# A change to a kernel

A Trainium2 kernel in raw Bass. Each change is traced through the code before it is run; then its result is given, and at the end why.

## The inputs

From the reference program:

~~~python
D_MODEL = 1024
BATCH = 1
SEQ = 512
DEPTH = 2
N_EVEN = (DEPTH + 1) // 2
N_ODD = DEPTH // 2
GDN_HEAD_DIM = 128
GDN_WIDTH = D_MODEL // 2
GDN_HEADS = GDN_WIDTH // GDN_HEAD_DIM
CONV_K = 4
CHUNK = 64
S5_WIDTH = D_MODEL - GDN_WIDTH
S5_GROUP = 16
S5_GROUPS = S5_WIDTH // S5_GROUP
S5_STATE = 64
SB_HEAD_DIM = 128
SB_HEADS = D_MODEL // SB_HEAD_DIM
QBLOCK = 128
FFN_HIDDEN = -(-8 * D_MODEL // (3 * 256)) * 256
EVEN_IN = 4 * GDN_WIDTH + 2 * GDN_HEADS + S5_WIDTH
NORM_EPS = 1e-6
kernel_name = "hybrid_gdn_s5_stickbreak_adaln"
~~~

The reference program's inputs, by name, type and shape:

~~~text
x: float32 [1, 512, 1024]
c: float32 [1, 1024]
ada_w: float32 [2, 1024, 6144]
ada_b: float32 [2, 6144]
norm_mix_w: float32 [2, 1024]
norm_ffn_w: float32 [2, 1024]
ffn_w_in: float32 [2, 1024, 5632]
ffn_w_out: float32 [2, 2816, 1024]
hy_w_in: float32 [1, 1024, 2568]
hy_conv_w: float32 [1, 4, 1536]
hy_a_log: float32 [1, 4]
hy_dt_bias: float32 [1, 4]
hy_head_norm_w: float32 [1, 128]
s5_lam_re: float32 [1, 32, 64]
s5_lam_im: float32 [1, 32, 64]
s5_log_dt: float32 [1, 32]
s5_b_re: float32 [1, 32, 64, 16]
s5_b_im: float32 [1, 32, 64, 16]
s5_c_re: float32 [1, 32, 16, 64]
s5_c_im: float32 [1, 32, 16, 64]
s5_d: float32 [1, 512]
s5_glu_w: float32 [1, 512, 512]
s5_glu_b: float32 [1, 512]
hy_w_out: float32 [1, 1024, 1024]
sb_w_in: float32 [1, 1024, 3072]
sb_w_out: float32 [1, 1024, 1024]
final_norm_w: float32 [1024]
~~~

## The kernel

This version passes the check below. Parts that the changes do not touch are left out, as marked.

~~~python
from contextlib import ExitStack
import numpy as np
import concourse.bass as bass
from concourse import mybir
F32 = mybir.dt.float32
F32R = mybir.dt.float32r
I32 = mybir.dt.int32
ALU = mybir.AluOpType
ACT = mybir.ActivationFunctionType
AX = mybir.AxisListType
P = 128
T = 512
D = 1024
KT = D // P
TT = T // P
# ... lines 16 to 20 left out
G, GH, GP = 32, 16, 64
PAIRS = G // 2
SC = 8
NC = T // SC
HALVES = (12, 10)
FT = sum(HALVES)
B_U, B_QKV, B_Z, B_GLU, B_OUT0, B_FF0 = 0, 4, 16, 20, 24, 32
# ... lines 28 to 49 left out
def trunk(nc, x, c, ada_w, ada_b, norm_mix_w, norm_ffn_w, ffn_w_in, ffn_w_out, hy_w_in, hy_conv_w,
# ... lines 51 to 54 left out
    with ctx:
        base = -(-nc.sbuf_base // 64) * 64
        def at(name, offset, shape, dt=F32):
            return nc.alloc_sbuf_tensor_at(name, shape, dt, offset=base + round(offset * KB))
# ... lines 59 to 62 left out
        hn_hi = at("hn_hi", 64, [P, KT, T], F32R)
        hn_lo = at("hn_lo", 80, [P, KT, T], F32R)
        ff_hi = at("ff_hi", 96, [P, 12, T], F32R)
        ff_lo = at("ff_lo", 120, [P, 12, T], F32R)
# ... lines 67 to 75 stand in the diff
        bb_re, bb_im = (at(n, 117 + i, [P, PAIRS, GH]) for i, n in enumerate(("bb_re", "bb_im")))
        w_ba = at("w_ba", 119, [P, KT, 8])
        w_ba_hi, w_ba_lo = at("w_ba_hi", 119.25, [P, KT, 8], F32R), at("w_ba_lo", 119.5, [P, KT, 8], F32R)
        u_perm = at("u_perm", 96, [P, 4, SC, NC])
        v_re = at("v_re", 120, [P, PAIRS, SC + 1, GH])
        v_im = at("v_im", 129, [P, PAIRS, SC + 1, GH])
# ... lines 82 to 88 left out
        v_t = at("v_t", 154, [P, PAIRS // 2, SC + 1, GH])
        wt_t = at("wt_t", 186, [P, 1024])
        turn_sin, turn_cos = at("turn_sin", 170, [P, PAIRS, NC]), at("turn_cos", 198.5, [P, PAIRS, NC])
        turn_t = at("turn_t", 202.5, [P, PAIRS, 32])
        scan_a, scan_b = at("scan_a", 178, [P, PAIRS, NC]), at("scan_b", 182, [P, PAIRS, NC])
        pw_re, pw_im = (at(n, 176.25 + 0.5625 * i, [P, SC + 1, PAIRS])
# ... lines 95 to 126 left out
        def small(name, shape, dt=F32):
# ... lines 128 to 130 left out
        ident, ones, triu, tril, below = (small(n, [P, P])
# ... lines 132 to 134 left out
        tmp = [small(f"tmp{i}", [P, T]) for i in range(2)]
        S = at("S", 194.5, [P, NH, P])
        sq = small("sq", [P, T])
        sq_sum = small("sq_sum", [P, T])
# ... lines 139 to 141 left out
        vb = small("vb", [P, 97])
        ada_bias = small("ada_bias", [P, 96])
        mod = small("mod", [P, 96])
        c_col, c_act = small("c_col", [P, 8]), small("c_act", [P, 8])
        n_scale = small("n_scale", [P, KT])
        cst = small("cst", [P, 2])
        ss, rstd = small("ss", [P, TT]), small("rstd", [P, TT])
# ... lines 149 to 155 left out
        turn_n, turn_m = small("turn_n", [P, 2, PAIRS]), small("turn_m", [P, 2, PAIRS])
        decay = small("decay", [P, PAIRS])
        lam = small("lam", [P, 12, PAIRS])
# ... lines 159 to 161 left out
        EPS_C, ONE_C = cst[:, 0:1], cst[:, 1:2]
        CONV, NMIX, NFFN, NFIN, S5D, GLUB, HNW = 0, 48, 64, 80, 88, 92, 96
        banks = ctx.enter_context(nc.psum_tensor("banks", [P, 8, T], F32))
        bank = [banks[:, i, :] for i in range(8)]
# ... lines 166 to 168 left out
        def sem(name):
            return ctx.enter_context(nc.semaphore(name))
# ... lines 171 to 173 left out
        x_in, vec_in, c_in, lam_in, bc_in, gdn_in = (sem(n) for n in (
            "x_loaded", "vectors_loaded", "c_loaded", "lambda_loaded", "b_and_c_loaded",
            "gdn_vectors_loaded"))
# ... lines 177 to 182 stand in the diff
        ada1_ld = [sem(f"ada1_loaded{s}") for s in range(2)]
        ada_used, mod_sum, mod_done = sem("ada_tiles_used"), sem("mod_summed"), sem("mod_ready")
        sq_done, sq_added, ss_done = sem("squares_ready"), sem("squares_added"), sem("mean_square_ready")
        sd_done, diag_done, rb_done = sem("norm_root_ready"), sem("norm_diag_ready"), sem("norm_rows_ready")
        h_scaled, hi_norm, hn_done = sem("h_scaled"), sem("hn_hi_done"), sem("hn_done")
        dve_step, act_step, pool_step = sem("dve_steps"), sem("act_steps"), sem("pool_steps")
        dt_done, lam_exp, lam_trig = (sem(n) for n in ("dt_ready", "lambda_angles", "lambda_trig"))
        lam_t, pw_done, c_t, c_done, bb_done, v_done, wt_done, wt_t_done, w_done = (sem(n) for n in (
# ... lines 191 to 220 left out
            "sb_scores_done", "sb_scores_copied", "sb_exp", "sb_softplus"))
        sb_spe, sb_hi, sb_lo, sb_c, sb_w, sb_p, sb_o, sbo_hi, sbo_done = (sem(n) for n in (
# ... lines 223 to 229 stand in the diff
        out_done, out_added = sem("even_last_heads_projected"), sem("last_heads_added")
        fin_t, fin_copied, out_sem = sem("output_turned"), sem("output_copied"), sem("output_stored")
# ... lines 232 to 255 left out
        def _(sp):
            def load_slot(n, s, views, first=False):
                if not first:
                    sp.wait_ge(lo_done, n - 1)
                for dst, src in views:
                    sp.dma_start(dst, src).then_inc(raw_in[s], 16)
            def cols(wt, col, k=KT, width=256):
                def views(s):
                    half = k // 2
                    dst = raw[s][:, 0:k * width].rearrange("p (k m) -> p k m", k=k)
                    src = wt[:, bass.ds(col, width)].rearrange("(k p) m -> p k m", p=P)
                    return [(dst[:, 0:half, :], src[:, 0:half, :]), (dst[:, half:k, :], src[:, half:k, :])]
                return views
            def ada0_tile(part, t):
                n = 8 * part + t
                if n >= 18:
                    sp.wait_ge(ada_used, n - 1)
                src = ada_w[0].rearrange("(p t) n -> p t n", t=8)[:, t, part * D:(part + 1) * D]
                sp.dma_start(ada0_in[n % 2][:, :], src).then_inc(ada0_ld[n % 2], 16)
            x_rows = x[0].rearrange("(t p) d -> p t d", p=P)
            for t in range(TT):
                sp.dma_start(x_tok[:, t, :], x_rows[:, t, :]).then_inc(x_in, 16)
            w = hy_w_in[0]
            U0 = 4 * W + 2 * NH
            for g in range(8):
                rows = ada_w[0].rearrange("(p t) n -> p t n", t=8)[:, 2 * (g % 4):2 * (g % 4) + 2, :]
                sp.dma_start(ada_first[g // 2][:, 2 * (g % 2):2 * (g % 2) + 2, :],
                             rows[:, :, (g // 4) * D:(g // 4 + 1) * D]).then_inc(first_ld[g], 16)
# ... lines 284 to 292 left out
            for n in range(4, 6):
                load_slot(n, n % 2, cols(w, 256 * (n - 2))(n % 2))
            sp.wait_ge(u_out, 64)
            sp.wait_ge(v_done, 1)
# ... lines 297 to 308 stand in the diff
            for part in range(2, 5):
                for t in range(8):
                    ada0_tile(part, t)
# ... lines 312 to 314 left out
            for i in range(SC):
                if i == 0:
                    sp.wait_ge(y_done, 4)
                sp.dma_start(y_dram[i].rearrange("(g h) c -> h g c", h=GH),
                             u_rows[i * GH:(i + 1) * GH, :, :]).then_inc(y_out, 16)
# ... lines 320 to 330 left out
            def ffn(layer, slot):
                first = 0
                for half, n_f in enumerate(HALVES):
                    def in_slots(i):
                        for s in range(2):
                            sp.wait_ge(lo_done, slot + 2 * i + s - 1)
                            dst = raw[s][:, :].rearrange("p (k two m) -> p k two m", k=KT, two=2)
# ... lines 338 to 374 left out
        def _(pe):
# ... lines 376 to 379 left out
            def gemm(b, s, j, rhs_hi, rhs_lo, k_tiles=KT, width=256, units=1, last_tile=None):
                mh = whi[s][:, 0:k_tiles * width].rearrange("p (k m) -> p k m", k=k_tiles)
                ml = wlo[s][:, 0:k_tiles * width].rearrange("p (k m) -> p k m", k=k_tiles)
                c0, c1 = j * P, (j + 1) * P
# ... lines 384 to 391 left out
            def four_blocks(slot, unit, rhs_hi, rhs_lo, k_tiles=KT, first=False):
                for s in range(2):
                    slot_ready(slot + s)
                    for j in range(2):
                        r = 2 * s + j
                        if not first:
                            pe.wait_ge(block_free, unit + r - 3)
                        gemm(r, s, j, rhs_hi, rhs_lo, k_tiles)
# ... lines 400 to 412 left out
            def norm(n, mods=()):
                def mod_columns(part):
                    for k in range(KT):
                        last = pe.matmul(bank[3][:, 8 * part + k:8 * part + k + 1],
                                         ada1_acc[:, (part % 3) * D + k * P:(part % 3) * D + (k + 1) * P],
                                         ones[:, 0:1], start=True, stop=True)
                    return last
                pe.wait_ge(sq_added, 8 * (n + 1))
                for c_ in range(TT):
                    last = pe.matmul(bank[6][:, c_:c_ + 1], sq_sum[:, c_ * P:(c_ + 1) * P],
                                     ones[:, 0:1], start=True, stop=True)
                last.then_inc(ss_done, 1)
                if mods:
                    pe.wait_ge(ada_used, 64)
                    mod_columns(mods[0])
                pe.wait_ge(diag_done, n + 1)
                pe.matmul(bank[6][:, :], ones[:, :], diag[:, :, :].rearrange("p c i -> p (c i)"),
                          start=True, stop=True).then_inc(rb_done, 1)
                for part in mods[1:]:
                    last = mod_columns(part)
                if mods:
                    last.then_inc(mod_sum, 1)
            def mod_parts(part, accs, n_used):
                for n, acc in enumerate(accs):
                    pe.wait_ge(ada_used, n_used[n])
# ... lines 438 to 447 left out
            pe.wait_ge(x_in, 16 * TT)
            for k in range(KT):
                b = k % 4
                if k >= 4:
                    pe.wait_ge(x_done, k - 3)
# ... lines 453 to 456 left out
                if k == 3:
                    pe.wait_ge(lam_exp, 1)
                    pe.wait_ge(c_raw_in, 16 * 4)
                    for part in range(2):
                        for q in range(4):
                            last = pe.transpose(bank[4 + part][:, q * P:(q + 1) * P], c_raw[:, part, q, :],
                                                ident[:, :])
                    last.then_inc(c_t, 1)
# ... lines 465 to 473 stand in the diff
            for k in range(KT):
                last = pass3(bank[5][0:8, :], w_ba_hi[:, k, :], w_ba_lo[:, k, :], hn_hi[:, k, :],
                             hn_lo[:, k, :], k == 0, k == KT - 1)
            last.then_inc(ba_rows, 1)
            slot_ready(1)
            for j in range(2):
                gemm(2 + j, 1, j, hn_hi, hn_lo)
            pe.wait_ge(ba_copied, 1)
            pe.wait_ge(mod_done, 1)
            for t in range(TT):
                last = pe.transpose(bank[7][:, 300 + 8 * t:308 + 8 * t], ba_row[:, t * P:(t + 1) * P],
# ... lines 485 to 490 stand in the diff
                b = 4 + q % 3
                if q >= 3:
                    pe.wait_ge(k_done, q - 2)
                i0, par = 4 * (q // 2), q % 2
                rows = slice(64 * par, 64 * par + 64)
# ... lines 496 to 520 left out
            pe.wait_ge(u_in, 16 * SC)
            for part in range(2):
                for hb in range(2):
                    b = 4 + 2 * part + hb
                    for r in range(8):
# ... lines 526 to 536 stand in the diff
                    pe.wait_ge(block_free, B_Z + 2 * s + j - 3)
                    gemm(2 * s + j, s, j, hn_hi, hn_lo)
            pe.wait_ge(p_done, 4)
            pe.wait_ge(scan_done, 1)
            pe.wait_ge(m_done, 16 * (SC - 1))
            for q in range(4):
                if q == 3:
                    mod_parts(2, ada0_acc, (24, 32))
                    pe.wait_ge(mod_done, 2)
                par, i0 = q // 2, 8 * (q % 2)
# ... lines 547 to 887 left out
        def _(act):
            count = [0]
            def step(ins):
                count[0] += 1
                ins.then_inc(act_step, 1)
                act.wait_ge(act_step, count[0])
            def norm_root(n):
                act.wait_ge(ss_done, n + 1)
                act.activation(rstd[:, :], bank[6][:, 0:TT], ACT.Sqrt, bias=EPS_C, scale=1.0 / D)\
                   .then_inc(sd_done, 1)
# ... lines 898 to 905 left out
            act.activation(lam_raw[:, 2, :].rearrange("i (two p) -> i two p", two=2),
                           lam_raw[:, 3, 0:2].unsqueeze(2).to_broadcast([16, 2, GP]), ACT.Exp).then_inc(dt_done, 1)
            for part, src in enumerate((s5_c_re, s5_c_im)):
                rows = src[0].rearrange("(q g) h p -> (g h) q p", q=4)
                for two in range(2):
                    act.dma_start(c_raw[:, part, :, 64 * two:64 * two + 64], rows).then_inc(c_raw_in, 16)
# ... lines 912 to 926 left out
            def c_parts():
                act.wait_ge(c_t, 1)
                for par in range(2):
                    rows = slice(64 * par, 64 * par + 64)
                    for dst, b, scale in ((c_re, 4, 1.0), (nc_re, 4, -1.0), (nc_im, 5, -1.0)):
                        src = bank[b].rearrange("p (i two h) -> p i two h", two=2, h=GH)[rows, :, par, :]
                        last = act.activation(dst[rows, :, :], src, ACT.Copy, scale=scale)
                last.then_inc(c_done, 1)
# ... lines 935 to 949 stand in the diff
                act.wait_ge(raw_in[s], raw_value(n))
                if not first:
                    act.wait_ge(block_done, 2 * (n - 1))
                act.activation(whi[s][:, 0:width], raw[s][:, 0:width], ACT.Copy).then_inc(hi_done, 1)
            def hi_at(n0, i, per, s, width=2048):
                act.wait_ge(raw_in[s], 32 * (n0 // 2 + 1) + 16 * per * i)
                act.wait_ge(block_done, 2 * (n0 - 1) + 2 * per * i)
                act.activation(whi[s][:, 0:width], raw[s][:, 0:width], ACT.Copy).then_inc(hi_done, 1)
            def raw_value(n):
                return 32 * (n // 2 + 1)
            def norm_hi(n, shift, tiles=range(KT)):
                for k in tiles:
                    act.wait_ge(h_scaled, 8 * n + k + 1)
                    act.activation(hn_hi[:, k, :], tmp[k % 2][:, :], ACT.Identity,
                                   bias=mod[:, shift + k:shift + k + 1]).then_inc(hi_norm, 1)
            def norm(n, shift):
                norm_root(n)
                norm_hi(n, shift)
            def square(value, n, m, i=None):
                at_ = m if i is None else m + 4 * i
                act.wait_ge(block_free, value)
# ... lines 971 to 977 stand in the diff
            act.wait_ge(gdn_in, 32)
            act.activation(neg_a[:, :], neg_a[:, :], ACT.Exp).then_inc(neg_a_done, 1)
            for r in range(4):
                act.wait_ge(block_done, B_U + r + 1)
                act.activation(u_perm[:, r, :, :], perm(bank[r]), ACT.Copy).then_inc(block_free, 1)
                if r % 2:
                    hi(2 + r // 2, r // 2)
            def qkv(i):
                def tap(r):
                    act.wait_ge(block_done, B_QKV + 4 * i + r + 1)
                    if i == 0 and r == 0:
                        act.wait_ge(u_out, 64)
                    w3 = vb[:, CONV + 36 + r + 4 * i:CONV + 37 + r + 4 * i]
                    act.activation(conv[:, i, r, :], bank[r], ACT.Identity, scale=w3).then_inc(conv_tap, 1)
                def silu(r):
                    act.wait_ge(block_free, B_QKV + 4 * i + r + 1)
                    act.activation(conv[:, i, r, :], conv[:, i, r, :], ACT.Silu).then_inc(silu_done, 1)
                tap(0)
                tap(1)
                silu(0)
                hi_at(4, i, 2, 0)
                tap(2)
                silu(1)
                tap(3)
                silu(2)
                hi_at(5, i, 2, 1)
# ... lines 1004 to 1009 stand in the diff
            act.activation(beta[:, :, :], ba[:, :, 0:NH], ACT.Sigmoid).then_inc(beta_done, 1)
# ... lines 1011 to 1018 left out
            act.activation(k_fac[:, :, :], k_fac[:, :, :], ACT.Exp)
# ... lines 1020 to 1026 stand in the diff
                act.wait_ge(p_sum, q + 1)
                dst = (s_re, s_im)[q // 2]
# ... lines 1029 to 1035 stand in the diff
                    act.wait_ge(block_done, B_Z + r + 1)
                    act.activation(z_act[:, r, :], bank[r], ACT.Silu).then_inc(block_free, 1)
                hi(10 + s, s, 1024)
            for q in range(4):
                act.wait_ge(y_sum, q + 1)
                act.activation(u_pair[:, 8 * (q % 2):8 * (q % 2) + 8, q // 2, :], bank[4 + q].rearrange("p (g c) -> p g c", c=NC),
                               ACT.Copy).then_inc(y_done, 1)
            z_silu(0)
            z_silu(1)
            def drain(name, hd, dst, func=ACT.Copy):
# ... lines 1046 to 1049 left out
            for hd in range(NH):
                for w_, name in enumerate(("q", "k")):
                    q, b, _ = gp(name, hd)
                    act.wait_ge(gdn_done, q + 1)
                    if hd > 0:
                        act.wait_ge(qk_red, 2 * hd - 1 + w_)
                    act.activation(tmp[w_][:, :], bank[b], ACT.Square).then_inc(qk_sq, 1)
                    drain(name, hd, (q_tok, k_tok)[w_])
                drain("v", hd, v_tok)
            act.wait_ge(qk_red, 2 * NH)
            act.activation(qk_rn[:, :, :, :], qk_ss[:, :, :, :], ACT.Sqrt, bias=EPS_C).then_inc(qk_root, 1)
# ... lines 1061 to 1073 left out
            for r in range(4):
# ... lines 1075 to 1077 left out
                act.activation(tmp[r % 2][:, :], bank[r], ACT.Sigmoid,
                               bias=vb[:, GLUB + r:GLUB + r + 1]).then_inc(block_free, 1)
# ... lines 1080 to 1152 left out
            def projected(p_, m):
# ... lines 1154 to 1156 left out
                if kind < 2:
                    act.activation(sb_qk[:, kind, n + j, :], bank[b], ACT.Copy,
                                   scale=float(P) ** -0.5 if kind == 0 else 1.0).then_inc(block_free, 1)
# ... lines 1160 to 1222 left out
            for m in range(KT):
# ... lines 1224 to 1227 left out
                act.wait_ge(sq_added, 8 * 3 + m)
                act.activation(sq[:, :], h[:, m, :], ACT.Square).then_inc(sq_done, 1)
# ... lines 1230 to 1234 left out
            act.activation(rstd[:, :], ss[:, :], ACT.Sqrt, bias=EPS_C, scale=1.0 / D).then_inc(sd_done, 1)
            act.wait_ge(fin_rstd, 1)
            act.activation(out_tok[:, 3, :], out_tok[:, 3, :], ACT.Copy, scale=rstd[:, 3:4]).then_inc(tok_act, 1)
        @block.vector
        def _(dve):
            count = [0]
            def step(ins):
                count[0] += 1
                ins.then_inc(dve_step, 1)
# ... lines 1244 to 1251 stand in the diff
            step(dve.tensor_copy(lam[:, 0:3, :], bank[5][:, 0:48].rearrange("p (n i) -> p n i", n=3)))
            step(TTO(L(3), L(1), L(2), MUL))
            step(TTO(L(2), L(0), L(2), MUL))
            step(TS(L(2), L(2), -87.0, 87.0, MAX, MIN))
# ... lines 1256 to 1274 left out
            TS(L(7), L(7), -PI_BELOW, PI_BELOW, MAX, MIN).then_inc(lam_exp, 1)
# ... lines 1276 to 1308 left out
            def ada0_tile(part, t):
                n = 8 * part + t
                acc = ada0_acc[part % 2]
                if n == 0:
                    dve.wait_ge(c_ready, 1)
                if t == 0 and part % 2 == 0 and part > 0:
                    dve.wait_ge(mod_sum, part // 2)
                if n < 16:
                    dve.wait_ge(first_ld[n // 2], 16)
                    src = ada_first[n // 4][:, n % 4, :]
                else:
                    dve.wait_ge(ada0_ld[n % 2], 16 * (n // 2 - 7))
                    src = ada0_in[n % 2][:, :]
                if t == 0:
                    TS(acc[:, :], src, c_act[:, t:t + 1], None, MUL).then_inc(ada_used, 1)
                else:
                    dve.wait_ge(ada_used, n)
                    STT(acc[:, :], src, c_act[:, t:t + 1], acc[:, :], MUL, ADD)\
                        .then_inc(ada_used, 1)
            def mod_parts(n, part, parts=2):
# ... lines 1329 to 1331 left out
                TTO(mod[:, c_], bank[b][:, c_], ada_bias[:, c_], ADD).then_inc(mod_done, 1)
            def add_square(n, k):
                dve.wait_ge(sq_done if n else x_done, (8 * (n - 1) + k + 1) if n else k + 1)
                TTO(sq_sum[:, :], sq_sum[:, :], sq[:, :], ADD).then_inc(sq_added, 1)
# ... lines 1336 to 1343 left out
            def norm_diag(n):
                dve.wait_ge(sd_done, n + 1)
                step(dve.reciprocal(rstd[:, :], rstd[:, :]))
                TTO(diag[:, :, :], ident[:, :].unsqueeze(1).to_broadcast([P, TT, P]), bc(rstd[:, :], P), MUL)\
                    .then_inc(diag_done, 1)
            def norm_apply(n, scale_w, shift, slot=None):
                dve.wait_ge(mod_done, (1, 3, 4, 5)[n])
                step(STT(n_scale[:, :], mod[:, shift + 8:shift + 16], 1.0, vb[:, scale_w:scale_w + 8],
                         ADD, MUL))
                if slot is not None:
                    lo_half(slot, 0)
                dve.wait_ge(rb_done, n + 1)
                def scaled(k):
                    if k >= 2:
                        dve.wait_ge(hn_done, 8 * n + k - 1)
                    STT(tmp[k % 2][:, :], h[:, k, :], n_scale[:, k:k + 1], bank[6], MUL, MUL)\
                        .then_inc(h_scaled, 1)
                def rest(k):
                    dve.wait_ge(hi_norm, 8 * n + k + 1)
                    STT(hn_lo[:, k, :], tmp[k % 2][:, :], mod[:, shift + k:shift + k + 1],
                        hn_hi[:, k, :].bitcast(F32), ADD, SUB).then_inc(hn_done, 1)
                for k in range(KT):
                    scaled(k)
# ... lines 1367 to 1381 stand in the diff
            dve.tensor_copy(vb[:, :], bank[7][:, 192:289]).then_inc(vec_ready, 1)
            dve.wait_ge(pw_done, 1)
            dve.wait_ge(bc_in, 16 * 4)
            f_re = f_co[:, 0, :].unsqueeze(2).to_broadcast([P, PAIRS, GH])
# ... lines 1386 to 1389 left out
            step(TTO(bb_re[:, :, :], bb_re[:, :, :], t0, SUB))
            step(TTO(t0, b_re[:, :, :], f_im, MUL))
            step(TTO(bb_im[:, :, :], b_im[:, :, :], f_re, MUL))
# ... lines 1393 to 1406 stand in the diff
            def w_rows(part, half):
                a_, b_, dst, op = ((pr, pi, wt_re, SUB), (pi, pr, wt_im, ADD))[part]
                ii = slice(8 * half, 8 * half + 8)
                def b4(x_):
                    return x_[:, ii, :].unsqueeze(2).to_broadcast([P, 8, SC, GH])
                def p4(x_):
                    return x_[:, ii, :].unsqueeze(3).to_broadcast([P, 8, SC, GH])
                d_ = dst[:, ii, :, :]
                t_ = wt_t[:, :].rearrange("p (i j h) -> p i j h", i=8, j=SC)
                step(TTO(t_, b4(bb_im), p4(b_), MUL))
                step(TTO(d_, b4(bb_re), p4(a_), MUL))
                last = TTO(d_, d_, t_, op)
                if half:
# ... lines 1420 to 1429 stand in the diff
            dve.wait_ge(neg_a_done, 1)
            a4 = ba[:, :, NH:2 * NH]
            step(TTO(a4, a4, dt_b[:, :].unsqueeze(1).to_broadcast([P, TT, NH]), ADD))
            step(TS(g_t[0][:, :, :], a4, -1.0, None, MUL))
            TTO(g_t[0][:, :, :], g_t[0][:, :, :], a4, MAX).then_inc(g_abs, 1)
            def states_turned(at_):
                c_, s_ = turn_cos[:, :, :], turn_sin[:, :, :]
                re, im, a, b = s_re[:, :, :], s_im[:, :, :], scan_a[:, :, :], scan_b[:, :, :]
                def scans(dst, src, lo_):
                    for i in range(lo_, lo_ + 8):
                        last = dve.tensor_tensor_scan(dst[:, i, :], decay[:, i:i + 1].to_broadcast([P, NC]),
                                                      src[:, i, :], 0.0, MUL, ADD)
# ... lines 1442 to 1448 stand in the diff
                    step(TTO(a, a, b, ADD))
                elif at_ == 2:
                    step(TTO(b, re, s_, MUL))
                    step(TTO(re, im, c_, MUL))
                elif at_ == 3:
                    step(TTO(im, re, b, SUB))
                    scans(s_re, scan_a, 0)
                elif at_ == 4:
                    scans(s_re, scan_a, 8)
                elif at_ == 5:
                    scans(scan_b, s_im, 0)
                elif at_ == 6:
                    scans(scan_b, s_im, 8)
                elif at_ == 7:
                    step(TTO(a, b, s_, MUL))
                    step(TTO(im, b, c_, MUL))
                elif at_ == 8:
                    step(TTO(b, re, s_, MUL))
                    step(TTO(im, im, b, ADD))
                elif at_ == 9:
# ... lines 1469 to 1475 stand in the diff
                    w_ = CONV + 12 * (3 - s) + 4 * i + r
                    d_ = conv[:, i, r, s:T]
                    last = STT(d_, bank[r][:, 0:T - s], vb[:, w_:w_ + 1], d_, MUL, ADD)
                    if s < 3:
                        step(last)
                last.then_inc(block_free, 1)
                if r == 1:
# ... lines 1483 to 1494 stand in the diff
                neg_a[:, :].unsqueeze(1).to_broadcast([P, TT, NH]), MUL, MUL).then_inc(g_done, 1)
            dve.wait_ge(gc_sum, 1)
            step(dve.tensor_copy(gc[:, :, :], bank[7][:, 340:356].rearrange("p (c n) -> p c n", c=TT)))
# ... lines 1498 to 1510 stand in the diff
            mod_parts(1, 2)
            for part in range(4, 6):
                for t in range(8):
                    ada0_tile(part, t)
# ... lines 1515 to 1527 left out
            for hd in range(NH):
                for w_ in range(2):
                    dve.wait_ge(qk_sq, 2 * hd + w_ + 1)
# ... lines 1531 to 1774 left out
        def _(pool):
            count = [0]
            def step(ins):
                count[0] += 1
                ins.then_inc(pool_step, 1)
                pool.wait_ge(pool_step, count[0])
            MUL, ADD, SUB = ALU.mult, ALU.add, ALU.subtract
# ... lines 1782 to 1788 left out
            select(ident[:, :], [[-1, P]], 0, 1, ALU.not_equal, 1.0).then_inc(consts, 1)
# ... lines 1790 to 1804 left out
            pool.memset(pw_im[:, 0, :], 0.0).then_inc(pw0_done, 1)
            pool.wait_ge(pw0_done, 1)
            for par in range(2):
                rows = slice(64 * par, 64 * par + 64)
                for dst, src in ((b_re, s5_b_re), (b_im, s5_b_im)):
                    pool.dma_start(dst[rows, :, :], src[0].rearrange("(i two) p h -> two p i h", two=2)[par])\
                        .then_inc(bc_in, 16)
            pool.dma_start(w_ba[:, :, :], hy_w_in[0][:, 4 * W:4 * W + 8].rearrange("(k p) n -> p k n", p=P))\
                .then_inc(ba_in, 16)
# ... lines 1814 to 1878 stand in the diff
                pool.tensor_tensor(kd_tok[:, hd, :, :], k_tok[:, hd, :, :], bc(k_fac[:, :, hd], P), MUL)\
# ... lines 1880 to 1888 left out
            for hd in range(NH):
# ... lines 1890 to 1893 left out
                pool.tensor_tensor(DaT[:, hd, :, :], LT[:, hd, :, :],
                                   bd16[:, :].unsqueeze(1).to_broadcast([P, TT, P]), MUL).then_inc(dat_done, 1)
            for half in range(2):
                with pool.Fori(1, 5) as i:
                    for s in range(2):
                        pool.wait_ge(ada_used, 45 + 8 * half + s + 2 * i)
# ... lines 1900 to 1921 left out
~~~

## The check

Each version is built for the chip and then run in the instruction-level simulator with its race detector on. The run must end, and the outputs must be finite and agree with the reference within bounds. A version can fail by a data race, a semaphore race, a deadlock, NaN or inf, wrong values, a read of memory that it has not written, or a refusal by the build. The simulator fills memory that was never written with NaN and refuses most reads of bytes that still belong to an earlier tile. The race detector takes semaphore waits and drains, with what follows from them, as order. Queue order serves between TensorE's matmuls and transposes, except in the row-tile case below; on another engine it does not order a compute instruction's write after an earlier compute instruction's read, whatever the distance. It also counts as data races, when nothing orders them, two engines on one PSUM bank and 32-partition quadrant, reads included; two matmuls from different row tiles of one tiling mode into one bank and quadrant; and two Pool instructions in which different Q7 cores both read or both write the same 16 partitions, the cores being counted from each operand's start partition. A wait on an engine's compute instruction covers its earlier compute instructions. Most reads of SBUF or PSUM bytes last written under another tensor's name are refused, padding included.

## Change 1, to the kernel above

~~~diff
--- before.py
+++ after.py
@@ -67,9 +67,11 @@
         ada1_in = [at(f"ada1_in{s}", 144 + 12 * s, [P, 3072]) for s in range(2)]
         ada1_acc = at("ada1_acc", 168, [P, 3072])
         x_tok = at("x_tok", 64, [P, TT, D])
+        x_sq = at("x_sq", 154, [P, TT, D])
+        x_n = at("x_n", 120, [P, KT, T])
         lam_raw = at("lam_raw", 182, [16, 4, P])
         ada_first = [at(f"ada_first{g}", o, [P, 4, D]) for g, o in enumerate((48, 96, 138, 80))]
-        w_in = at("w_in", 104, [P, 2, PAIRS, P])
+        w_in = [at(f"w_in{n}", o, [P, PAIRS // 2, P]) for n, o in enumerate((112, 116, 186, 194.5))]
         b_re, b_im = (at(n, 112 + i, [P, PAIRS, GH]) for i, n in enumerate(("b_re", "b_im")))
         c_re, nc_re, nc_im = (at(n, 114 + i, [P, PAIRS, GH])
                               for i, n in enumerate(("c_re", "nc_re", "nc_im")))
@@ -177,6 +179,7 @@
         consts = sem("constants_ready")
         vec_t, vec_ready, c_ready = sem("vectors_turned"), sem("vectors_ready"), sem("c_ready")
         x_t, x_done = sem("x_turned"), sem("x_copied")
+        xn_tok, xn_t, xn_done = sem("x_normed"), sem("x_normed_turned"), sem("x_normed_copied")
         ada0_ld = [sem(f"ada0_loaded{s}") for s in range(2)]
         first_ld = [sem(f"ada_first{g}_loaded") for g in range(8)]
         ba_rows, ba_copied = sem("ba_rows_summed"), sem("ba_rows_copied")
@@ -223,7 +226,7 @@
             "sb_log", "sb_softplus_hi", "sb_softplus_split", "sb_sums_done", "sb_exponents",
             "sb_weights", "sb_values_done", "sb_out_hi", "sb_out_ready"))
         pw0_done, neg_a_done = sem("power_zero_set"), sem("decay_rates_ready")
-        turn_done, c_raw_in = sem("turn_tables_ready"), sem("c_raw_loaded")
+        c_raw_in = sem("c_raw_loaded")
         sb_abs, cons_r = sem("sb_abs"), sem("rounded_constants")
         g_abs, g_ln, beta_done, qk_red, o_red, oz_done, glu_hi = (sem(n) for n in (
             "decay_input_abs", "softplus_log", "beta_ready", "qk_squares_summed", "o_squares_summed", "o_gated", "glu_product_hi"))
@@ -297,12 +300,12 @@
             for j in range(SC):
                 sp.dma_start(u_rows[j * GH:(j + 1) * GH, :, :],
                              u_dram[j].rearrange("(g h) c -> h g c", h=GH)).then_inc(u_in, 16)
+            for n in range(6, 8):
+                load_slot(n, n % 2, cols(w, 256 * (n - 2))(n % 2))
             sp.wait_ge(k_done, 8)
             for j in range(1, SC):
                 sp.dma_start(m_in[j * GH:(j + 1) * GH, :, j * GH:P],
                              m_in[0:GH, :, 0:P - j * GH]).then_inc(m_done, 16)
-            for n in range(6, 8):
-                load_slot(n, n % 2, cols(w, 256 * (n - 2))(n % 2))
             load_slot(8, 0, cols(w, 256 * 6)(0))
             load_slot(9, 1, cols(w, 256 * 7)(1))
             sp.wait_ge(scan_done, 1)
@@ -465,9 +468,18 @@
             pe.wait_ge(vec_in, 16 * 8)
             pe.transpose(bank[7][:, 96:192], vec_a[:, :], ident[0:96, 0:96])
             pe.transpose(bank[7][:, 192:289], vec_b[:, :], ident[0:97, 0:97]).then_inc(vec_t, 1)
-            norm(0)
+            for k in range(KT):
+                pe.wait_ge(xn_tok, TT)
+                pe.wait_ge(x_done, min(KT, k + 5))
+                if k >= 4:
+                    pe.wait_ge(xn_done, k - 3)
+                for t in range(TT):
+                    last = pe.transpose(bank[k % 4][:, t * P:(t + 1) * P], x_tok[:, t, k * P:(k + 1) * P],
+                                        ident[:, :])
+                last.then_inc(xn_t, 1)
             pe.wait_ge(vec_ready, 1)
             mod_parts(0, ada0_acc, (8, 16))
+            pe.wait_ge(xn_done, KT)
             as_tiles_come(0, B_U, 0, (0, 1), lambda w_: w_[:, :].rearrange("p (k two m) -> p k two m", k=KT, two=2))
             pe.wait_ge(c_done, 1)
             pe.wait_ge(ba_split, 2)
@@ -485,6 +497,7 @@
                                     ident[0:8, 0:8])
             last.then_inc(ba_sum, 1)
             four_blocks(2, B_QKV, hn_hi, hn_lo)
+            four_blocks(4, B_QKV + 4, hn_hi, hn_lo)
             pe.wait_ge(bb_done, 1)
             pe.wait_ge(v_done, 1)
             for q in range(8):
@@ -526,11 +539,10 @@
                         for par in range(2):
                             i = 8 * hb + r
                             last = pe.matmul(bank[b][64 * par:64 * par + 64, r * NC:(r + 1) * NC],
-                                             w_in[:, part, i, 64 * par:64 * par + 64],
+                                             w_in[2 * part + hb][:, r, 64 * par:64 * par + 64],
                                              u_rows[:, 2 * i + par, :], start=True, stop=True)
                     last.then_inc(p_sum, 1)
-            with pe.Fori(1, 3) as i:
-                four_blocks(2 + 2 * i, B_QKV + 4 * i, hn_hi, hn_lo)
+            four_blocks(6, B_QKV + 8, hn_hi, hn_lo)
             def z_blocks(s):
                 slot_ready(8 + s)
                 for j in range(2):
@@ -935,15 +947,25 @@
             act.wait_ge(lam_exp, 1)
             act.activation(lam[:, 11, :], lam[:, 8, :], ACT.Sin)
             act.activation(lam[:, 10, :], lam[:, 7, :], ACT.Sin).then_inc(lam_trig, 1)
+            def squares(t):
+                act.wait_ge(x_in, 16 * TT)
+                return act.activation(x_sq[:, t, :], x_tok[:, t, :], ACT.Square, accum_out=ss[:, t:t + 1])
+            for t in range(TT):
+                last = squares(t)
+            last.then_inc(ss_done, 1)
             for k in range(KT):
                 act.wait_ge(x_t, k + 1)
-                act.activation(h[:, k, :], bank[k % 4], ACT.Copy)
-                if k > 0:
-                    act.wait_ge(sq_added, k)
-                act.activation(sq[:, :], bank[k % 4], ACT.Square).then_inc(x_done, 1)
+                act.activation(h[:, k, :], bank[k % 4], ACT.Copy).then_inc(x_done, 1)
                 if k == 3:
                     c_parts()
-            norm_root(0)
+            act.wait_ge(ss_done, 1)
+            act.activation(rstd[:, :], ss[:, :], ACT.Sqrt, bias=EPS_C, scale=1.0 / D).then_inc(sd_done, 1)
+            act.wait_ge(diag_done, 1)
+            for t in range(TT):
+                act.activation(x_tok[:, t, :], x_tok[:, t, :], ACT.Copy, scale=rstd[:, t:t + 1]).then_inc(xn_tok, 1)
+            for k in range(KT):
+                act.wait_ge(xn_t, k + 1)
+                act.activation(x_n[:, k, :], bank[k % 4], ACT.Copy).then_inc(xn_done, 1)
             act.wait_ge(ba_in, 16)
             act.activation(w_ba_hi[:, :, :], w_ba[:, :, :], ACT.Copy).then_inc(ba_split, 1)
             def hi(n, s, width=2048, first=False):
@@ -971,7 +993,10 @@
                 act.wait_ge(sq_added, 8 * n + at_)
                 act.activation(sq[:, :], h[:, at_, :], ACT.Square).then_inc(sq_done, 1)
             hi(0, 0, first=True)
-            norm_hi(0, 0)
+            act.wait_ge(h_scaled, 1)
+            for k in range(KT):
+                act.activation(hn_hi[:, k, :], x_n[:, k, :], ACT.Identity, bias=mod[:, k:k + 1],
+                               scale=n_scale[:, k:k + 1]).then_inc(hi_norm, 1)
             hi(1, 1, first=True)
             act.wait_ge(ba_rows, 1)
             act.activation(ba_row[:, :], bank[5][0:8, :], ACT.Copy).then_inc(ba_copied, 1)
@@ -1004,6 +1029,7 @@
                 silu(3)
             act.preload_act_table(ACT.Silu)
             qkv(0)
+            qkv(1)
             act.wait_ge(g_abs, 1)
             step(act.activation(g_t[0][:, :, :], g_t[0][:, :, :], ACT.Exp, scale=-1.0))
             act.activation(g_t[0][:, :, :], g_t[0][:, :, :], ACT.Ln, bias=ONE_C).then_inc(g_ln, 1)
@@ -1020,7 +1046,7 @@
             act.activation(s_fac[:, :, :], s_fac[:, :, :], ACT.Exp).then_inc(gates, 1)
             for q in range(8):
                 act.wait_ge(wt_t_done, q + 1)
-                act.activation(w_in[:, q // 4, 4 * (q % 4):4 * (q % 4) + 4, :],
+                act.activation(w_in[q // 2][:, 4 * (q % 2):4 * (q % 2) + 4, :],
                                bank[4 + q % 3].rearrange("p (i m) -> p i m", i=4), ACT.Copy)\
                    .then_inc(w_done, 1)
             for q in range(4):
@@ -1029,7 +1055,6 @@
                 act.activation(dst[:, 8 * (q % 2):8 * (q % 2) + 8, :],
                                bank[4 + q].rearrange("p (i c) -> p i c", c=NC), ACT.Copy).then_inc(p_done, 1)
             act.preload_act_table(ACT.Silu)
-            qkv(1)
             qkv(2)
             def z_silu(s):
                 for r in (2 * s, 2 * s + 1):
@@ -1244,8 +1269,6 @@
                 dve.wait_ge(dve_step, count[0])
             TTO, TS, STT = dve.tensor_tensor, dve.tensor_scalar, dve.scalar_tensor_tensor
             MUL, ADD, SUB, MAX, MIN = ALU.mult, ALU.add, ALU.subtract, ALU.max, ALU.min
-            dve.memset(sq_sum[:, :], 0.0).then_inc(dve_step, 1)
-            count[0] += 1
             def L(i):
                 return lam[:, i, :]
             dve.wait_ge(lam_t, 1)
@@ -1367,15 +1390,17 @@
                     if k >= 1:
                         rest(k - 1)
                 rest(KT - 1)
-                if n > 0:
-                    dve.memset(sq_sum[:, :], 0.0)
+                dve.memset(sq_sum[:, :], 0.0)
                 if slot is not None:
                     lo_half(slot, 1).then_inc(lo_done, 1)
             def norm(n, scale_w, shift, slot=None):
                 norm_diag(n)
                 norm_apply(n, scale_w, shift, slot)
-            for k in range(KT):
-                add_square(0, k)
+            for k in range(4):
+                ada0_tile(0, k)
+            dve.wait_ge(sd_done, 1)
+            dve.reciprocal(rstd[:, :], rstd[:, :]).then_inc(diag_done, 1)
+            for k in range(4, KT):
                 ada0_tile(0, k)
             dve.wait_ge(vec_t, 1)
             dve.tensor_copy(ada_bias[:, :], bank[7][:, 96:192])
@@ -1393,14 +1418,22 @@
             TTO(bb_im[:, :, :], bb_im[:, :, :], t0, ADD).then_inc(bb_done, 1)
             for t in range(4):
                 ada0_tile(1, t)
-            norm_diag(0)
             for t in range(4, 8):
                 ada0_tile(1, t)
             dve.wait_ge(ba_split, 1)
             TTO(w_ba_lo[:, :, :], w_ba[:, :, :], w_ba_hi[:, :, :].bitcast(F32), SUB).then_inc(ba_split, 1)
             lo(0, 0)
             mod_parts(0, 0)
-            norm_apply(0, NMIX, 0)
+            step(STT(n_scale[:, :], mod[:, 8:16], 1.0, vb[:, NMIX:NMIX + 8], ADD, MUL))
+            dve.wait_ge(xn_done, KT)
+            for k in range(KT):
+                if k >= 2:
+                    dve.wait_ge(hn_done, k - 1)
+                TS(tmp[k % 2][:, :], x_n[:, k, :], n_scale[:, k:k + 1], mod[:, k:k + 1], MUL, ADD)\
+                    .then_inc(h_scaled, 1)
+                dve.wait_ge(hi_norm, k + 1)
+                dve.wait_ge(h_scaled, k + 1)
+                TTO(hn_lo[:, k, :], tmp[k % 2][:, :], hn_hi[:, k, :].bitcast(F32), SUB).then_inc(hn_done, 1)
             lo(1, 1)
             pr = pw_re[:, 0:SC, :][:, ::-1, :].rearrange("p k i -> p i k")
             pi = pw_im[:, 0:SC, :][:, ::-1, :].rearrange("p k i -> p i k")
@@ -1420,10 +1453,60 @@
                     last.then_inc(wt_done, 1)
                 else:
                     step(last)
-            w_rows(0, 0)
+            def v_rows(which, half):
+                ii = slice(8 * half, 8 * half + 8)
+                def c4(x_):
+                    return x_[:, ii, :].unsqueeze(2).to_broadcast([P, 8, SC + 1, GH])
+                def p4(x_):
+                    return x_[:, :, ii].rearrange("p k i -> p i k").unsqueeze(3).to_broadcast([P, 8, SC + 1, GH])
+                dst, a_, b_ = ((v_re, c_re, nc_im), (v_im, nc_im, nc_re))[which]
+                t_, d_ = v_t[:, :, :, :], dst[:, ii, :, :]
+                dve.wait_ge(c_done, 1)
+                step(TTO(t_, c4(b_), p4(pw_im), MUL))
+                step(TTO(d_, c4(a_), p4(pw_re), MUL))
+                last = TTO(d_, d_, t_, ADD)
+                if which and half:
+                    last.then_inc(v_done, 1)
+                else:
+                    step(last)
+            def doubled(src):
+                t_c, t_s = turn_m[:, 0, :], turn_m[:, 1, :]
+                step(TTO(t_c, src[:, 1, :], src[:, 1, :], MUL))
+                step(TTO(t_s, src[:, 0, :], src[:, 1, :], MUL))
+                step(TTO(turn_n[:, 0, :], src[:, 0, :], src[:, 0, :], MUL))
+                step(TTO(turn_n[:, 1, :], t_s, t_s, ADD))
+                step(TTO(turn_n[:, 0, :], turn_n[:, 0, :], t_c, SUB))
+            def turn_tables():
+                step(TTO(decay[:, :], lam[:, 6, :], lam[:, 6, :], MUL))
+                step(TTO(decay[:, :], decay[:, :], decay[:, :], MUL))
+                step(TTO(decay[:, :], decay[:, :], decay[:, :], MUL))
+                doubled(lam[:, 10:12, :])
+                doubled(turn_n)
+                doubled(turn_n)
+                dve.memset(turn_cos[:, :, 0], 1.0)
+                step(dve.memset(turn_sin[:, :, 0], 0.0))
+                n = 1
+                while n < NC:
+                    shape = [P, PAIRS, n]
+                    c_, s_ = (turn_n[:, q, :].unsqueeze(2).to_broadcast(shape) for q in range(2))
+                    c0, s0 = turn_cos[:, :, 0:n], turn_sin[:, :, 0:n]
+                    c1, s1 = turn_cos[:, :, n:2 * n], turn_sin[:, :, n:2 * n]
+                    w_ = turn_t[:, :, 0:n]
+                    step(TTO(w_, s0, s_, MUL))
+                    step(TTO(c1, c0, c_, MUL))
+                    step(TTO(c1, c1, w_, SUB))
+                    step(TTO(w_, c0, s_, MUL))
+                    step(TTO(s1, s0, c_, MUL))
+                    step(TTO(s1, s1, w_, ADD))
+                    n *= 2
+                    if n < NC:
+                        doubled(turn_n)
+            v_rows(0, 0)
+            v_rows(0, 1)
             lo(2, 0)
-            w_rows(0, 1)
             lo(3, 1)
+            v_rows(1, 0)
+            v_rows(1, 1)
             dve.wait_ge(ba_sum, 1)
             step(dve.tensor_copy(ba[:, :, :], bank[7][:, 300:332].rearrange("p (c n) -> p c n", c=TT)))
             dve.wait_ge(gdn_in, 32)
@@ -1442,7 +1525,6 @@
                     step(last)
                 if at_ == 0:
                     dve.wait_ge(p_done, 4)
-                    dve.wait_ge(turn_done, 1)
                     step(TTO(a, re, c_, MUL))
                 elif at_ == 1:
                     step(TTO(b, im, s_, MUL))
@@ -1469,7 +1551,7 @@
                     step(TTO(b, re, c_, MUL))
                 elif at_ == 10:
                     TTO(re, b, a, SUB).then_inc(scan_done, 1)
-                    dve.memset(sq_sum[:, :], 0.0)
+                    dve.memset(sq_sum[:, :], 0.0).then_inc(sq_added, 8)
             def conv_block(i, r):
                 dve.wait_ge(conv_tap, 4 * i + r + 1)
                 for s in range(1, 4):
@@ -1483,12 +1565,16 @@
                     lo(4 + 2 * i, 0)
                 if r == 3:
                     lo(5 + 2 * i, 1)
-            conv_block(0, 0)
+            for r in range(4):
+                conv_block(0, r)
+            w_rows(0, 0)
+            w_rows(0, 1)
+            conv_block(1, 0)
             w_rows(1, 0)
-            conv_block(0, 1)
+            conv_block(1, 1)
+            conv_block(1, 2)
+            conv_block(1, 3)
             w_rows(1, 1)
-            conv_block(0, 2)
-            conv_block(0, 3)
             dve.wait_ge(g_ln, 1)
             step(STT(g_t[1][:, :, :], a4, 0.0, g_t[0][:, :, :], MAX, ADD))
             STT(g_log[:, :, :], g_t[1][:, :, :], -1.0,
@@ -1498,13 +1584,20 @@
             dve.tensor_copy(s_fac[:, :, :], bank[7][:, 356:372].rearrange("p (c n) -> p c n", c=TT))
             TTO(k_fac[:, :, :], bank[7][:, 356:372].rearrange("p (c n) -> p c n", c=TT), gc[:, :, :], SUB)\
                 .then_inc(gc_diff, 1)
-            for i in range(1, 3):
-                for r in range(4):
-                    if i == 1 and r == 0:
-                        states_turned(0)
-                    conv_block(i, r)
-                    for at_ in ((1, 2), (3,), (4, 5), (6,), (7,), (8,), (9, 10), ())[4 * i + r - 4]:
-                        states_turned(at_)
+            turn_tables()
+            states_turned(0)
+            states_turned(1)
+            states_turned(2)
+            conv_block(2, 0)
+            for at_ in (3, 4, 5):
+                states_turned(at_)
+            conv_block(2, 1)
+            for at_ in (6, 7, 8):
+                states_turned(at_)
+            conv_block(2, 2)
+            for at_ in (9, 10):
+                states_turned(at_)
+            conv_block(2, 3)
             for part in range(2, 4):
                 for t in range(8):
                     ada0_tile(part, t)
@@ -1814,65 +1907,8 @@
             pool.dma_start(neg_a[:, :], hy_a_log.to_broadcast([P, NH]))\
                 .then_inc(gdn_in, 16)
             pool.dma_start(dt_b[:, :], hy_dt_bias.to_broadcast([P, NH])).then_inc(gdn_in, 16)
-            pool.wait_ge(c_done, 1)
-            pool.wait_ge(pw_done, 1)
-            for half in range(2):
-                ii = slice(8 * half, 8 * half + 8)
-                def c4(x_):
-                    return x_[:, ii, :].unsqueeze(2).to_broadcast([P, 8, SC + 1, GH])
-                def p4(x_):
-                    return x_[:, :, ii].rearrange("p k i -> p i k").unsqueeze(3).to_broadcast([P, 8, SC + 1, GH])
-                t_ = v_t[:, :, :, :]
-                for dst, a_, b_ in ((v_re, c_re, nc_im), (v_im, nc_im, nc_re)):
-                    d_ = dst[:, ii, :, :]
-                    pool.tensor_tensor(t_, c4(b_), p4(pw_im), MUL)
-                    step(pool.tensor_tensor(d_, c4(a_), p4(pw_re), MUL))
-                    last = pool.tensor_tensor(d_, d_, t_, ADD)
-                    if dst is v_im and half:
-                        last.then_inc(v_done, 1)
-                    else:
-                        step(last)
-            pool.wait_ge(hn_done, 8)
-            pool.wait_ge(v_done, 1)
+            pool.wait_ge(ada_used, 12)
             pool.memset(m_in[:, :, :], 0.0).then_inc(m_zero, 1)
-            tt = pool.tensor_tensor
-            step(tt(decay[:, :], lam[:, 6, :], lam[:, 6, :], MUL))
-            step(tt(decay[:, :], decay[:, :], decay[:, :], MUL))
-            tt(decay[:, :], decay[:, :], decay[:, :], MUL)
-            def doubled(src):
-                t_c, t_s = turn_m[:, 0, :], turn_m[:, 1, :]
-                step(tt(t_c, src[:, 1, :], src[:, 1, :], MUL))
-                step(tt(t_s, src[:, 0, :], src[:, 1, :], MUL))
-                step(tt(turn_n[:, 0, :], src[:, 0, :], src[:, 0, :], MUL))
-                step(tt(turn_n[:, 1, :], t_s, t_s, ADD))
-                step(tt(turn_n[:, 0, :], turn_n[:, 0, :], t_c, SUB))
-            doubled(lam[:, 10:12, :])
-            doubled(turn_n)
-            doubled(turn_n)
-            pool.wait_ge(c_t, 1)
-            pool.wait_ge(ss_done, 1)
-            pool.wait_ge(hn_done, 8)
-            pool.memset(turn_cos[:, :, 0], 1.0)
-            step(pool.memset(turn_sin[:, :, 0], 0.0))
-            n = 1
-            while n < NC:
-                shape = [P, PAIRS, n]
-                c_, s_ = (turn_n[:, q, :].unsqueeze(2).to_broadcast(shape) for q in range(2))
-                c0, s0 = turn_cos[:, :, 0:n], turn_sin[:, :, 0:n]
-                c1, s1 = turn_cos[:, :, n:2 * n], turn_sin[:, :, n:2 * n]
-                w_ = turn_t[:, :, 0:n]
-                step(tt(w_, s0, s_, MUL))
-                step(tt(c1, c0, c_, MUL))
-                step(tt(c1, c1, w_, SUB))
-                step(tt(w_, c0, s_, MUL))
-                step(tt(s1, s0, c_, MUL))
-                last = tt(s1, s1, w_, ADD)
-                n *= 2
-                if n < NC:
-                    step(last)
-                    doubled(turn_n)
-                else:
-                    last.then_inc(turn_done, 1)
             pool.wait_ge(gates, 1)
             for hd in range(NH):
                 pool.wait_ge(qn_done, hd + 1)
~~~

### Trace

1. The hunks, in order.
- Buffers: x_sq at 154 to 170 KB, x_n at 120 to 136. w_in becomes four 4 KB tiles at 112, 116, 186 and 194.5.
- Semaphores: xn_tok, xn_t and xn_done are new; turn_done goes.
- SP: slots 6 and 7 load before the k_done wait.
- PE: norm(0) gives way to eight groups of transposes of x_tok into banks 0 to 3; four_blocks(4) moves ahead; w_in is reindexed; the Fori is opened.
- ACT: squares with accum_out into ss, root, scaling of x_tok in place, x_n copies, new hn_hi, qkv(1) earlier, w_in copies reindexed.
- DVE: initial memset and add_square(0,k) dropped; bare reciprocal increments diag_done; new hn_lo loop; v_rows, doubled and turn_tables come from Pool; sq_added raised by 8 on a memset; conv, w_rows and scans reordered.
- Pool: v and turn work removed; the m_in memset waits for ada_used 12.

2. Is x_tok safe to scale in place? The squares read it, and `last.then_inc(ss_done, 1)` is followed by `act.wait_ge(ss_done, 1)`, which covers all four reads. PE's first transposes read it too; ACT waits `x_t, k + 1` up to 8 before scaling. PE then waits `xn_tok, TT`. hn_hi shares 64 to 80 KB with x_tok, and ACT has waited for xn_t 8 before writing it. Closed.

3. Banks 0 to 3 on the second round. At k=0 PE waits x_done 5, which covers the read of bank 0 from first-round k=4. At k=3 it waits 8, for bank 3. At k=4 it waits xn_done 1, for bank 0; at k=7, xn_done 4, for bank 3. The later gemms follow `pe.wait_ge(xn_done, KT)`. No conflict is left.

4. The new hn loop. DVE writes n_scale through a step, then waits xn_done 8. At k=0, TS writes tmp[0] and raises h_scaled to 1; ACT starts after h_scaled 1 and reads n_scale and mod, both finished. DVE waits hi_norm 1 and h_scaled 1, and writes hn_lo[0]. At k=2 hn_done 1 covers the read of tmp[0]; at k=7 hn_done 6 covers tmp[1]. Totals are h_scaled 8, hi_norm 8 and hn_done 8, as before.

5. Overlap of x_n (120 to 136) with v_re (120 to 129) and v_im (129 to 138). DVE reaches v_rows after hi_norm 8 and h_scaled 8, so both readers of x_n are done. v_t at 154 lies over x_sq; sd_done 1, waited by DVE, is after the squares. v_rows waits c_done, and pw_done was waited earlier on DVE. Its products are stepped before they are read. The added rows hold.

6. w_in. ACT's q=2 and q=3 write w_in[1] at 116 to 120 KB, over bb_re and bb_im at 117 to 119, which w_rows(1, ...) reads on DVE. Can the copy come first? k_fac is written by DVE with `gc_diff` after w_rows(1,1), and ACT takes its Exp before these copies; the wait itself is in left-out lines 1011 to 1018. q=4 and q=5 write w_in[2] over wt_t at 186; the last user of wt_t is w_rows(1,1), again before gc_diff. The index q//2 agrees with 2*part+hb: q=5 is part 1, half 0, tile 2. Other tenants of 194.5 to 198.5 before S are not all printed. Nothing printed breaks here.

7. m_in. Its address is left out. Value 12 of ada_used covers tiles 0 to 11, thus ada_first[2]; v_done no longer guards the memset. The printed lines do not decide more.

8. Slots and blocks. four_blocks(4) needs lo_done for slots 4 and 5, which conv_block(0,1) and (0,3) give. Its block_free wait at r=0 is 8-3 = 5, met by conv_block(0,0). Slot 6 needs lo_done 5, then ACT's hi_at and lo(6) in conv_block(1,1). SP waits u_out 64 and v_done 1 first; v_done is set in DVE before conv_block(0,0). No cycle in this part. DVE runs conv_block(1,3) before waiting g_ln, and ACT runs qkv(1) before g_ln: consistent.

9. turn_tables. Writes and doubled() are stepped, and the tables precede states_turned(0) on the same engine, so dropping the turn_done wait loses nothing. The final table step is awaited.

10. Cumulative counts after removing norm(0), one semaphore at a time.
- ss_done: PE gave 1; ACT's last square now gives 1.
- sd_done: norm_root(0) gave 1; the new Sqrt gives 1.
- diag_done: norm_diag(0) gave 1; the reciprocal gives 1.
- sq_added: add_square gave 8; `dve.memset(sq_sum[:, :], 0.0).then_inc(sq_added, 8)` gives 8.
- mod_done: mod_parts(0, 0) still gives 1.
- rb_done: PE's norm gave 1 by `start=True, stop=True).then_inc(rb_done, 1)`. No added line increments rb_done.

11. Is the missing rb_done count needed? norm_apply keeps `dve.wait_ge(rb_done, n + 1)`, and the diff does not touch it. Only n=0 is replaced; the tuple `(1, 3, 4, 5)[n]` serves n = 1, 2 and 3. Before the change norm(0) made rb_done 1 and norm(1) made it 2, meeting the wait at n=1. Now PE's norm(1) waits sq_added 16 and diag_done 2, both reachable, and raises rb_done from 0 to 1. DVE in norm_apply(1) waits for 2. The next increment is in PE's norm(2), behind sq_added 24, whose later squares depend on h after the work fed by norm 1. DVE cannot issue h_scaled 9, ACT's norm_hi(1) stops, hn_done stays at 8, and PE has no operand for the next projections. Can another increment stand in? The printed PE norm is the only visible source, and a left-out source would have made the old n + 1 wait loose.

12. Weighing. Steps 2 to 5, 8 and 9 close; steps 6 and 7 lean on left-out lines, with no printed fault. The rb_done deficit of one is certain on every schedule. The forecast is that the first block completes its opening normalization and mixing, then the kernel stops for ever at norm 1 with DVE waiting for rb_done 2 while it holds 1.

Verdict before the run: it deadlocks (chance of passing: 5 in 100).

### Result

The version failed with a data race.

~~~text
RaceCondition: Single-core race (core 0)
READ(mod_175) without proper synchronization with prior op WRITE(mod_175) which is DVE instruction #94, but this READ is only synchronized with DVE instructions through #91.
Prior Instruction I-7297 : DVE TensorTensor wait:S[mod_summed]>=1 out=[dt.float32@mod_175_set:[[96, 128], [1, 16]]] in=[dt.float32@banks_set+3584:[[4096, 128], [1, 16]], dt.float32@ada_bias_174_set:[[96, 128], [1, 16]]] op=AluOpType.add  update:S[mod_ready]++1
Current Instruction I-7298 : DVE TensorScalarPtr out=[dt.float32@n_scale_178_set:[[8, 128], [1, 8]]] in=[dt.float32@mod_175_set+8:[[96, 128], [1, 8]], 1, dt.float32@vb_173_set+48:[[97, 128], [1, 8]]] op0=AluOpType.add reverse0=False op1=AluOpType.mult reverse1=False apply_transpose=False is_tensor_scalar_addr=False is_scalar_tensor_tensor=True is_tensor_tensor_scan=False negate_second_output=False  update:S[dve_steps]++1
~~~

## Trying a fix

DVE instruction #94, I-7297, is the add in `mod_parts(0, 0)` that writes `mod` and raises `mod_ready`. I-7298, the new `step(STT(n_scale[:, :], mod[:, 8:16], ...))`, reads `mod` with order only through #91. The change replaced `norm_apply(0, NMIX, 0)` by this line and lost its `dve.wait_ge(mod_done, 1)`; queue order does not make the result visible. A wait just before the line is needed; it also covers the loop's reads of `mod` and the earlier copy to `vb`. The same replacement dropped an `rb_done` count, as steps 10 and 11 show: norm 1 would wait for 2 and find 1. One increment on PE's `vec_a` transpose restores every later value, whereas a lowered wait in `norm_apply` would leave any left-out wait on `rb_done` short.

~~~diff
--- before.py
+++ after.py
@@ -467,5 +467,5 @@
                     last.then_inc(c_t, 1)
             pe.wait_ge(vec_in, 16 * 8)
-            pe.transpose(bank[7][:, 96:192], vec_a[:, :], ident[0:96, 0:96])
+            pe.transpose(bank[7][:, 96:192], vec_a[:, :], ident[0:96, 0:96]).then_inc(rb_done, 1)
             pe.transpose(bank[7][:, 192:289], vec_b[:, :], ident[0:97, 0:97]).then_inc(vec_t, 1)
             for k in range(KT):
@@ -1425,4 +1425,5 @@
             lo(0, 0)
             mod_parts(0, 0)
+            dve.wait_ge(mod_done, 1)
             step(STT(n_scale[:, :], mod[:, 8:16], 1.0, vb[:, NMIX:NMIX + 8], ADD, MUL))
             dve.wait_ge(xn_done, KT)
~~~

The `mod_done` wait follows its only needed increment on DVE, so it cannot block and orders the add before all new reads. `rb_done` is 1 before norm 1 and 2 only after that norm's matmul, as before the change. No space is added. The remaining risk is a second fault hidden by the early stop: the moved `v_rows` and `w_rows`, the tiles of `w_in`, and `m_in`, whose addresses or waits are partly left out. Chance of passing: 66 in 100.

The patched version passed the check.

The pass confirms the `mod_done` wait as a cure in the simulator; the patch was not run on a chip. The `rb_done` hunk, not run alone, supplies a stand-in count: the transpose readies no rows, yet value 2 still needs norm 1's matmul. Lowering the wait in `norm_apply` was the other place; that a left-out line waits on `rb_done` was only a guess of the try. "The same replacement dropped an `rb_done` count" is false: PE's change from `norm(0)` dropped it. Nothing of the change is given up.

## Why change 1 failed

The rule that decides the case is in the check: waits and drains make order, and queue position on VectorE does not. Before the change `norm_apply(0, NMIX, 0)` opened with `dve.wait_ge(mod_done, (1, 3, 4, 5)[n])`, which is 1 for n = 0.

A chip is at risk too. The Trainium skill's VectorE page says the DRAIN does not make a same-engine read-after-write safe. This exact pair was not run on a chip.

The trace in hindsight. Step 4 went wrong: it takes up the new code with "DVE writes n_scale through a step" and never asks what orders the read of `mod[:, 8:16]` inside that step. Its phrase "n_scale and mod, both finished" holds for the readers after the step, not for the step's own read. Step 10 counted mod_done as 1 but looked for no waiter. Step 11 quoted the tuple `(1, 3, 4, 5)[n]` and said that only n = 0 was replaced, yet did not note that this replacement discarded the wait for 1.

The rb_done deficit of steps 10 and 11 holds by the printed counts. The patched version does not have it, since a PE transpose before norm 1 now gives the missing count. The failing version never got so far, so the hang was not run. Step 12 ranked it first although the race, at norm 0, comes earlier.

To carry over. When a helper call is replaced by open code, list every wait inside the helper, and for each read in the new code check that a wait or a drain covers the last write of the bytes it reads, also when that write stands earlier on the same queue of an engine other than TensorE.
